# A change to a kernel

A Trainium2 kernel in Tile for eight cores. Each change is traced through the code before it is run; then its result is given, and at the end why.

## The inputs

From the reference program:

~~~python
D_MODEL = 1024
BATCH = 1
SEQ = 256
DEPTH = 2
N_META = 16
Q_BLOCK = 128
ROPE_THETA = 500000.0
RMS_EPS = 1e-6
MLA_HEADS = 8
MLA_NOPE = 64
MLA_ROPE = 32
MLA_V = 64
MLA_Q_RANK = 384
MLA_KV_RANK = 256
DIFF_HEADS = 4
DIFF_DH = 64
DIFF_ROPE = DIFF_DH // 4
D_FF = -(-(8 * D_MODEL) // (3 * 256)) * 256
COL_Q_LAT = MLA_Q_RANK
COL_KV_LAT = MLA_KV_RANK
COL_K_ROPE = MLA_ROPE
COL_DIFF_Q = DIFF_HEADS * 2 * DIFF_DH
COL_DIFF_K = DIFF_HEADS * 2 * DIFF_DH
COL_DIFF_V = DIFF_HEADS * 2 * DIFF_DH
COL_GATE_A = D_MODEL
COL_GATE_B = D_MODEL
IN_COLS = COL_Q_LAT + COL_KV_LAT + COL_K_ROPE + COL_DIFF_Q + COL_DIFF_K + COL_DIFF_V + COL_GATE_A + COL_GATE_B
kernel_name = "hybrid_mla_diffattn_gated_block"
_drawn_inputs = setup_float32
def setup_float32(seed: int = 0) -> dict:
    key = jax.random.key(0)
    ks = jax.random.split(key, 20)
    f32 = jnp.float32
    def w(k, shape, fan_in):
        return jax.random.normal(k, shape, f32) * (fan_in ** -0.5)
    def gain(k, shape):
        return 1.0 + 0.02 * jax.random.normal(k, shape, f32)
    return {
        "x": jax.random.normal(ks[0], (BATCH, SEQ, D_MODEL), f32),
        "meta_tokens": jax.random.normal(ks[1], (N_META, D_MODEL), f32),
        "norm_mix_pre": gain(ks[2], (DEPTH, D_MODEL)),
        "norm_mix_post": gain(ks[3], (DEPTH, D_MODEL)),
        "norm_ffn_pre": gain(ks[4], (DEPTH, D_MODEL)),
        "norm_ffn_post": gain(ks[5], (DEPTH, D_MODEL)),
        "w_in": w(ks[6], (DEPTH, D_MODEL, IN_COLS), D_MODEL),
        "mla_q_norm": gain(ks[7], (DEPTH, MLA_Q_RANK)),
        "mla_kv_norm": gain(ks[8], (DEPTH, MLA_KV_RANK)),
        "mla_w_uq": w(ks[9], (DEPTH, MLA_Q_RANK, MLA_HEADS * (MLA_NOPE + MLA_ROPE)), MLA_Q_RANK),
        "mla_w_ukv": w(ks[10], (DEPTH, MLA_KV_RANK, MLA_HEADS * (MLA_NOPE + MLA_V)), MLA_KV_RANK),
        "w_o_mla": w(ks[11], (DEPTH, MLA_HEADS * MLA_V, D_MODEL), MLA_HEADS * MLA_V),
        "diff_lambda": 0.1 * jax.random.normal(ks[12], (DEPTH, 4, DIFF_DH), f32),
        "diff_subln": gain(ks[13], (DEPTH, 2 * DIFF_DH)),
        "w_o_diff": w(ks[14], (DEPTH, DIFF_HEADS * 2 * DIFF_DH, D_MODEL), DIFF_HEADS * 2 * DIFF_DH),
        "w_out": w(ks[15], (DEPTH, D_MODEL, D_MODEL), D_MODEL),
        "w_gate_up": w(ks[16], (DEPTH, D_MODEL, 2 * D_FF), D_MODEL),
        "w_down": w(ks[17], (DEPTH, D_FF, D_MODEL), D_FF),
    }
def setup_float32(seed=0):
    import zlib
    import numpy as np
    out = dict(_drawn_inputs(seed))
    spreads = {}
    factors = {'norm_ffn_post': 3.379,
     'mla_q_norm': 8.0,
     'mla_kv_norm': 7.302,
     'diff_lambda': 8.0,
     'diff_subln': 7.788}
    for name, (base, spread) in spreads.items():
        noise = np.random.default_rng([zlib.crc32(name.encode()), seed]).standard_normal(out[name].shape)
        drawn = base * np.exp(spread * noise) if base else spread * noise
        out[name] = __import__('jax').numpy.asarray(drawn.astype(out[name].dtype))
    for name, factor in factors.items():
        out[name] = (out[name] * factor).astype(out[name].dtype)
    return out
def setup_inputs():
    return {k: jnp.asarray(v).astype(jnp.bfloat16) for k, v in setup_float32(0).items()}
~~~

## The kernel

This version passes the check below. Parts that the changes do not touch are left out, as marked.

~~~python
import math
import numpy as np
import ml_dtypes
import concourse.bass as bass
from concourse import mybir
F16 = mybir.dt.float16
BF = mybir.dt.bfloat16
F32 = mybir.dt.float32
ACT = mybir.ActivationFunctionType
ALU = mybir.AluOpType
AX = mybir.AxisListType
NCORES = 8
T = 272
TS = 34
D = 1024
NC8 = 8
EPS = 1e-6
# ... lines 18 to 20 left out
KEYS = [(0, 102), (102, 204), (204, 272)]
# ... lines 22 to 26 left out
        "w_down": (None, c, None),
    }
def _rope(length, rot):
# ... lines 30 to 36 stand in the diff
    t = {}
    sel = np.zeros((8, 50, TS), np.float32)
    for r in range(8):
        for i in range(TS):
            tok = TS * r + i
            if r == 0:
                sel[r, (34 + tok) if tok < 16 else (tok - 16), i] = 1
# ... lines 44 to 49 left out
    rotd = np.zeros((128, 128), np.float32)
    for s in range(2):
        for m in range(8):
            rotd[64 * s + m + 8, 64 * s + m] = -1
            rotd[64 * s + m, 64 * s + m + 8] = 1
    rotm = np.zeros((128, 96), np.float32)
    for m in range(16):
# ... lines 57 to 68 stand in the diff
    for s in range(2):
        for hh in range(2):
            rd[64 * s + 8 * hh:64 * s + 8 * hh + 8, 0] = cd.T
            rd[64 * s + 8 * hh:64 * s + 8 * hh + 8, 1] = sd.T
    h[:, :, H_RK:H_RK + 544] = rd.reshape(128, 544)
    rm = np.zeros((128, 2, T))
# ... lines 75 to 95 left out
def kernel(tc, ins, outs):
# ... lines 97 to 101 left out
    tab = {k: nc.inline_tensor(v, name="tab_" + k) for k, v in _tables().items()}
    head = pid // 2
    par = pid % 2
    parv = pidv % 2
    part = pidt % 2
    x0 = nc.s_assert_within(pid * 34 - ((pid + 7) // 8) * 16, 0, 222,
                            skip_runtime_bounds_check_because="0 on core 0, else 34 * pid - 16 with pid <= 7")
    L2 = range(2)
    ENG = mybir.EngineType
    with tc.sbuf_pool(name="persist", bufs=1) as P, \
            tc.sbuf_pool(name="work", bufs=1) as W, \
            tc.psum_pool(name="ps", bufs=8) as PS:
        def psum(dt=F32):
            return PS.tile([128, 512 if dt == F32 else 1024], dt, name="ps_t", tag="p")
        hg = [[P.tile([128, 8, 4, TS], F16, name=f"hg{l}{f}") for f in L2] for l in L2]
        latg = [P.tile([128, 8, 6, TS], F16, name=f"latg{l}") for l in L2]
        gtg = [P.tile([128, 8, 2, TS], F16, name=f"gtg{l}") for l in L2]
        odg = [P.tile([128, 8, TS], F16, name=f"odg{l}") for l in L2]
        oag = [P.tile([128, 4, TS], F16, name=f"oag{l}") for l in L2]
        h2g = [[P.tile([128, 8, 4, TS], F16, name=f"h2g{l}{f}") for f in L2] for l in L2]
        ffg = [[P.tile([128, 8, 4, TS], F16, name=f"ffg{l}{f}") for f in L2] for l in L2]
        fing = P.tile([TS, 8, D], BF, name="fing")
        rT = P.tile([128, 8, TS], F32, name="rT")
        xm = P.tile([50, D], BF, name="xm")
        sel = P.tile([50, TS], BF, name="sel")
        tabb = P.tile([128, B_END], BF, name="tabb")
        tabh = P.tile([128, H_END], F16, name="tabh")
        tabm = P.tile([128, 224], F16, name="tabm")
        ropek = P.tile([96, 2, TS], F16, name="ropek")
        identf = P.tile([128, 128], F32, name="identf")
        growa = P.tile([16, 128], BF, name="growa")
        growb = P.tile([60, 128], BF, name="growb")
        lamr = P.tile([128, 2, 4, 64], BF, name="lamr")
# ... lines 135 to 142 left out
        for i, nm in enumerate(["norm_mix_post", "norm_ffn_pre", "norm_ffn_post"]):
            nc.gpsimd.dma_start(out=growb[16 * i:16 * i + 16, :], in_=ins[nm].rearrange("l (c p) -> (l c) p", p=128))
        nc.gpsimd.dma_start(out=growb[58:60, :], in_=ins["diff_subln"][:, :])
        state = {"gate": None}
        def dma(dst, src):
            i = nc.sync.dma_start(out=dst, in_=src)
            if state["gate"] is not None:
                tc.add_manual_dep(i.ins, state["gate"].ins.name, mybir.DependencyInfo(
                    mybir.DependencyClass.Sync, mybir.DependencyReason.DATA), reason="exchange first")
            return i
        wt = {}
# ... lines 154 to 158 left out
        def load_lat(l):
            w = wtile("lat", [128, 8, 672])
            for f in range(2):
                dma(w[:, 4 * f:4 * f + 4], win(l)[:, 4 * f:4 * f + 4, 0:672])
        def load_df(l, gs):
            if 0 in gs:
                wtile("df", [128, 3, 8, 128])
            for g in gs:
                dma(wt["df"][:, g], win(l)[:, :, bass.ds(head * 128 + (672 + 512 * g), 128)])
        def load_ukv(l):
            dma(wtile("uq", [128, 3, 96])[:], ins["mla_w_uq"][l].rearrange("(k p) n -> p k n", p=128))
            dma(wtile("kv", [128, 2, 128])[:], ins["mla_w_ukv"][l].rearrange("(k p) n -> p k n", p=128))
        def load_gate(l):
            w = wtile("gt", [128, 8, 256])
            dma(w[:], win(l)[:, :, bass.ds(pid * 256 + 2208, 256)])
        def load_wod(l):
            w = wtile("od", [128, 4, D])
            for f in range(2):
                dma(w[:, 2 * f:2 * f + 2], ins["w_o_diff"][l].rearrange("(h d) n -> d h n", d=128)[:, 2 * f:2 * f + 2])
        def load_woa(l):
            w = wtile("oa", [128, 4, D])
            for f in range(2):
                dma(w[:, 2 * f:2 * f + 2], ins["w_o_mla"][l].rearrange("(q a) n -> q a n", a=4)[:, 2 * f:2 * f + 2])
        def load_out(l):
            w = wtile("out", [128, 8, D])
            for f in range(4):
                dma(w[:, 2 * f:2 * f + 2], ins["w_out"][l].rearrange("(k p) n -> p k n", p=128)[:, 2 * f:2 * f + 2])
        def load_gu(l):
            w = wtile("gu", [128, 2, 8, 352])
            src = ins["w_gate_up"][l].rearrange("(k p) n -> p k n", p=128)
            for g in range(2):
                for f in range(2):
                    dma(w[:, g, 4 * f:4 * f + 4], src[:, 4 * f:4 * f + 4, bass.ds(pid * 352 + 2816 * g, 352)])
        def load_dn(l):
            w = wtile("dn", [128, 3, D])
            dma(w[:, 0:2], ins["w_down"][l, 0:256].rearrange("(k p) n -> p k n", p=128))
            dma(w[0:96, 2], ins["w_down"][l, 256:352])
# ... lines 196 to 198 left out
        EPSI = {n * EPS: i for i, n in enumerate([1024, 384, 128])}
        epst = P.tile([128, 4], F32, name="epst")
        for e, i in EPSI.items():
            nc.vector.memset(epst[:, i:i + 1], e)
        onesb = P.tile([128, 128], BF, name="onesb")
        nc.vector.memset(onesb[:], 1.0)
        ones15 = P.tile([128, 128], BF, name="ones15")
        nc.vector.memset(ones15[:], 1.5)
        identb = tabb[:, B_ID:B_ID + 128]
        tri = tabb[:, B_TRI:B_TRI + 102]
# ... lines 209 to 216 stand in the diff
        rm2 = tabh[0:96, H_RM:H_RM + 544].rearrange("p (a t) -> p a t", a=2)
        gains = P.tile([128, 64], F32, name="gains")
        glat = P.tile([128, 2, 5], F32, name="glat")
        gsub = P.tile([128, 2], F32, name="gsub")
        nlam = P.tile([128, 2], F32, name="nlam")
        lam_init = [0.8 - 0.6 * math.exp(-0.3 * l) for l in L2]
        def g(i, l):
            return gains[:, 16 * i + 8 * l:16 * i + 8 * l + 8]
        def bc(ap2, n):
            return ap2.unsqueeze(2).to_broadcast([128, ap2.shape[1], n])
        def bcm(ap2, n):
            return ap2.unsqueeze(1).to_broadcast([ap2.shape[0], n, ap2.shape[1]])
        def twice(ap2):
            return bcm(ap2, 2)
        def late_constants():
# ... lines 232 to 252 left out
        with tc.collective(replica_groups=[list(range(NCORES))], shared_outs=shared, sems=21) as cc:
            sems = list(cc.sems)
            def send(dst, src, rearrange=None, repeat=None, **sizes):
                s = sems.pop(0)
                inc = cc.remote_dma_broadcast_einops(dst, src, remote_sem=s, repeat=repeat, rearrange=rearrange,
                                                     sizes=sizes or None)
                trig = cc.last_trigger
                cc.wait_inc(s, inc, acquire=[dst], expected_ns=2500)
                return getattr(trig, "ins", trig)
# ... lines 262 to 269 stand in the diff
                ss = psum()
                n = sum(a.shape[1] for a in srcs) // width
                i = 0
                sqs = []
                for j, a in enumerate(srcs):
# ... lines 275 to 280 stand in the diff
                                         start=(i == 0), stop=(i == n - 1))
                        i += 1
                return ss
            def rstd(ss, n, name, width=TS):
                r = W.tile([128, width], F32, name="rstd_" + name)
                rsqrt(r[:], ss[:, 0:width], n * EPS)
                return r
            def pre_norm(gi, l):
                ss = sumsq([rT[:].rearrange("p c t -> p (c t)")], "h")
# ... lines 290 to 295 stand in the diff
                h, rg, rs = pre_norm(gi, l)
                for f in range(2):
                    c = slice(4 * f, 4 * f + 4)
                    nc.vector.tensor_tensor(h[:, c], rg[:, c], bcm(rs[:], 4), op=ALU.mult)
                    trig = send(dst[f][:], h[:, c, :], repeat="R p c t -> S p R c t")
                return h, trig
            def add_residual(ps, gi, l):
                ss = sumsq([p[:, 0:136] for p in ps], "m")
                mg = W.tile([128, 8, TS], F32, name="mg")
                for f in range(2):
# ... lines 306 to 422 stand in the diff
                    projq(qp, wdf[:, 0], range(4, 8))
# ... lines 424 to 441 stand in the diff
                                         start=(k == 0), stop=(k == 2))
                    nc.gpsimd.tensor_copy(out=kT[64:96, :].rearrange("p (r t) -> p r t", t=TS), in_=lg[64:96, :, 5, :])
                    for i in range(4):
                        b, s = i // 2, i % 2
                        ext = 136 * (b + 1)
                        lq = qz[:, s, 68 * b:68 * b + 68]
                        sp = psum()
                        nc.tensor.matmul(sp[0:68, ext - 136:ext], lhsT=identb[0:68, 0:68], rhs=mdif, start=True, stop=False)
                        nc.tensor.matmul(sp[0:68, ext - 136:ext], lhsT=lq, rhs=kd[:, ext - 136:ext], start=False, stop=True)
                        if b:
                            nc.tensor.matmul(sp[0:68, 0:136], lhsT=lq, rhs=kd[:, 0:136], start=True, stop=True)
# ... lines 453 to 483 stand in the diff
                            for s in range(2):
                                nc.tensor.matmul(ptp[b][0:68, 68 * c:68 * c + 68],
# ... lines 486 to 521 stand in the diff
                        n = b - a
                        pta = psum()
                        for c in range(i + 1):
                            ca, cb = KEYS[c]
                            nc.tensor.matmul(pta[0:cb - ca, c * n:c * n + n],
                                             lhsT=pa_[0:n, i, ca:cb], rhs=dga[0:n, i, 0:n], start=True, stop=True)
                        nc.vector.tensor_copy(out=ptt[0:102, offs[i]:offs[i] + min(i + 1, 2) * n],
# ... lines 529 to 536 stand in the diff
                            ca, cb = KEYS[c]
                            nc.tensor.matmul(oap[0:64, a:b], lhsT=va[0:cb - ca, c],
                                             rhs=ptt[0:cb - ca, offs[i] + c * n:offs[i] + c * n + n],
                                             start=(c == 0), stop=(c == i))
                    nc.vector.scalar_tensor_tensor(
# ... lines 542 to 573 stand in the diff
                        for a in range(4):
                            nc.tensor.matmul(pas[c // 4][:, c % 4 * TS:c % 4 * TS + TS],
                                             lhsT=wt["oa"][:, a, c * 128:c * 128 + 128],
                                             rhs=oag[l][:, a], start=(a == 0), stop=(a == 3))
                    mix = [psum(), psum()]
                    for f in range(2):
                        c = slice(4 * f, 4 * f + 4)
                        nc.vector.tensor_tensor(ya[:, c], gg[:, c], pas[f][:, 0:136].rearrange(
                            "p (c t) -> p c t", t=TS), op=ALU.mult)
                        nc.vector.tensor_tensor(y[:, c], ya[:, c], yb[:, c], op=ALU.add)
                        for m in range(8):
                            for k in range(4 * f, 4 * f + 4):
# ... lines 586 to 604 stand in the diff
                            nc.tensor.matmul(ps[0:b - a, 0:T], lhsT=wgu[:, g_, k, a:b], rhs=h2l[k // 4][:, :, k % 4, :],
                                             start=(k == 0), stop=(k == 7))
                    gps = [psum() for _ in range(3)]
                    for f in range(2):
                        for m in range(3):
                            gu(gps[m], 0, m, range(4 * f, 4 * f + 4))
# ... lines 611 to 625 left out
                    for f in range(2):
                        fp = W.tile([128, 8, 4, TS], F16, name=f"part{f}")
                        pps = [psum() for _ in range(4)]
                        for ms in ([0, 1], [2]):
                            for c in range(4):
                                for m in ms:
                                    n = MS[m][1] - MS[m][0]
                                    cc_ = (4 * f + c) * 128
                                    nc.tensor.matmul(pps[c][:, 0:T], lhsT=wdn[0:n, m, cc_:cc_ + 128], rhs=fT[0:n, m],
                                                     start=(m == 0), stop=(m == 2))
                        for c in range(4):
                            s_ = pps[c][:, 0:T].rearrange("p (s t) -> p s t", t=TS)
                            if c % 2:
                                last = nc.scalar.copy(out=fp[:, :, c, :], in_=s_)
# ... lines 640 to 664 stand in the diff
~~~

## The check

Each version is built for the chip and then run in the instruction-level simulator with its race detector on. The run must end, and the outputs must be finite and agree with the reference within bounds. A version can fail by a data race, a semaphore race, a deadlock, NaN or inf, wrong values, a read of memory that it has not written, or a refusal by the build. The simulator fills memory that was never written with NaN and refuses most reads of bytes that still belong to an earlier tile. Tile gives a tile its slot at its first write; tiles of one tag take their slots in the order in which the code first writes them, while other ready work may be reordered; a deadlock over slots is found when the kernel is built. The race detector takes semaphore waits and drains, with what follows from them, as order. Queue order serves between TensorE's matmuls and transposes, except in the row-tile case below; on another engine it does not order a compute instruction's write after an earlier compute instruction's read, whatever the distance. It also counts as data races, when nothing orders them, two engines on one PSUM bank and 32-partition quadrant, reads included; two matmuls from different row tiles of one tiling mode into one bank and quadrant; and two Pool instructions in which different Q7 cores both read or both write the same 16 partitions, the cores being counted from each operand's start partition. A wait on an engine's compute instruction covers its earlier compute instructions. Most reads of SBUF or PSUM bytes last written under another tensor's name are refused, padding included.

## Change 1, to the kernel above

~~~diff
--- before.py
+++ after.py
@@ -30,7 +30,7 @@
     inv = 500000.0 ** (-np.arange(0, rot, 2, dtype=np.float64) / rot)
     ang = np.arange(length, dtype=np.float64)[:, None] * inv[None, :]
     return np.cos(ang), np.sin(ang)
-H_ROTD, H_I0, H_I1, H_R0, H_R1, H_RK, H_RQ, H_RM, H_END = np.cumsum([0, 128, 128, 128, 128, 128, 544, 272, 544])
+H_ROTD, H_RK, H_RQ, H_RM, H_END = np.cumsum([0, 128, 544, 272, 544])
 B_ID, B_TRI, B_DIF, B_END = np.cumsum([0, 128, 102, 136])
 def _tables():
     f16, bf = np.float16, ml_dtypes.bfloat16
@@ -57,12 +57,7 @@
         rotm[64 + m + 16, 64 + m] = -1
         rotm[64 + m, 64 + m + 16] = 1
     eye = np.eye(128)
-    low = (np.arange(128) < 64).astype(np.float32)[:, None]
     h[:, :, H_ROTD:H_ROTD + 128] = rotd
-    h[:, :, H_I0:H_I0 + 128] = eye * low
-    h[:, :, H_I1:H_I1 + 128] = eye * (1 - low)
-    h[:, :, H_R0:H_R0 + 128] = rotd * low
-    h[:, :, H_R1:H_R1 + 128] = rotd * (1 - low)
     t["tabm"] = np.concatenate([eye, rotm], 1).astype(f16)
     rd = np.zeros((128, 2, T))
     rd[:, 0] = 1
@@ -209,8 +204,16 @@
         mdif = tabb[0:68, B_DIF:B_DIF + 136]
         identh = tabm[:, 0:128]
         rotd = tabh[:, H_ROTD:H_ROTD + 128]
-        qi = [tabh[:, a:a + 128] for a in (H_I0, H_I1)]
-        qr = [tabh[:, a:a + 128] for a in (H_R0, H_R1)]
+        qhalf = P.tile([128, 2, 2, 128], F16, name="qhalf")
+        nc.gpsimd.memset(qhalf[:], 0.0)
+        qi = [qhalf[:, 0, f] for f in L2]
+        qr = [qhalf[:, 1, f] for f in L2]
+        warm_src = P.tile([128, 512], BF, name="warm_src")
+        nc.vector.memset(warm_src[:], 0.0)
+        def warm(n, cols=512):
+            wp = psum()
+            for _ in range(n):
+                nc.tensor.matmul(wp[:, 0:cols], lhsT=warm_src[:, 0:128], rhs=warm_src[:, 0:cols], start=True, stop=True)
         rotm = tabm[0:96, 128:224]
         rk2 = tabh[:, H_RK:H_RK + 544].rearrange("p (a t) -> p a t", a=2)
         rq2 = tabh[:, H_RQ:H_RQ + 272].rearrange("p (a t) -> p a t", a=2)
@@ -262,8 +265,8 @@
             def rsqrt(dst, src, eps):
                 n = src.shape[1]
                 t = W.tile([128, 136], F32, name="rsq_ln", bufs=2)
-                state["ln"] = nc.scalar.activation(t[:, 0:n], src, ACT.Ln, bias=epst[:, EPSI[eps]:EPSI[eps] + 1])
-                nc.scalar.activation(dst, t[:, 0:n], ACT.Exp, scale=-0.5)
+                nc.scalar.activation(t[:, 0:n], src, ACT.Ln, bias=epst[:, EPSI[eps]:EPSI[eps] + 1])
+                state["ln"] = nc.scalar.activation(dst, t[:, 0:n], ACT.Exp, scale=-0.5)
             def gate_on(i):
                 state["gate"] = i
             def sumsq(srcs, name, width=TS):
@@ -275,6 +278,8 @@
                     sq = W.tile([128, a.shape[1]], BF, name=f"sq_{name}{j}")
                     nc.scalar.activation(sq[:], a, ACT.Square)
                     sqs.append(sq)
+                if name == "m":
+                    warm(1)
                 for sq in sqs:
                     for c in range(sq.shape[1] // width):
                         nc.tensor.matmul(ss[:, 0:width], lhsT=onesb[:], rhs=sq[:, c * width:(c + 1) * width],
@@ -290,6 +295,7 @@
                 rg = W.tile([128, 8, TS], F32, name="rg")
                 nc.vector.tensor_tensor(rg[:], rT[:], bc(g(gi, l), TS), op=ALU.mult)
                 rs = rstd(ss, 1024, "h")
+                warm(1)
                 h = W.tile([128, 8, TS], F16, name="hloc")
                 return h, rg, rs
             def norm_send(gi, l, dst):
@@ -306,117 +312,126 @@
                     nc.vector.tensor_tensor(mg[:, 4 * f:4 * f + 4], ps[f][:, 0:136].rearrange("p (c t) -> p c t", t=TS),
                                             bc(g(gi, l)[:, 4 * f:4 * f + 4], TS), op=ALU.mult)
                 rs = rstd(ss, 1024, "m")
+                warm(4)
                 mn = W.tile([128, 8, TS], F32, name="mn")
                 nc.vector.tensor_tensor(mn[:], mg[:], bcm(rs[:], 8), op=ALU.mult)
                 nc.vector.tensor_tensor(rT[:], rT[:], mn[:], op=ALU.add)
-            xps = psum()
-            for c in range(8):
-                nc.tensor.matmul(xps[:, c * TS:(c + 1) * TS], lhsT=xm[:, c * 128:(c + 1) * 128], rhs=sel[:],
-                                 start=True, stop=True)
-            nc.vector.tensor_copy(out=rT[:].rearrange("p c t -> p (c t)"), in_=xps[:, 0:T])
-            gpa = psum(BF)
-            nc.tensor.transpose(gpa[:, 0:16], growa[:], identb[0:16, 0:16])
-            nc.vector.tensor_scalar(gains[:, 0:16], gpa[:, 0:16], 32.0, None, op0=ALU.mult)
-            for l in L2:
-                h, _ = norm_send(0, l, hg[l])
-                hgl = hg[l]
-                if l == 0:
+            with tc.manual_schedule(engines={ENG.PE, ENG.Activation, ENG.DVE}):
+                warm(6)
+                xps = psum()
+                for c in range(8):
+                    nc.tensor.matmul(xps[:, c * TS:(c + 1) * TS], lhsT=xm[:, c * 128:(c + 1) * 128], rhs=sel[:],
+                                     start=True, stop=True)
+                nc.vector.tensor_copy(out=rT[:].rearrange("p c t -> p (c t)"), in_=xps[:, 0:T])
+                gpa = psum(BF)
+                nc.tensor.transpose(gpa[:, 0:16], growa[:], identb[0:16, 0:16])
+                nc.vector.tensor_scalar(gains[:, 0:16], gpa[:, 0:16], 32.0, None, op0=ALU.mult)
+                warm(1)
+                for l in L2:
+                    h, _ = norm_send(0, l, hg[l])
+                    hgl = hg[l]
+                    if l == 0:
+                        gate_on(state["ln"])
+                        load_df(0, [0, 1])
+                    wlat = wt["lat"]
+                    lp, kp = psum(), psum()
+                    for m in range(5):
+                        for k in range(8):
+                            nc.tensor.matmul(lp[:, m * TS:(m + 1) * TS], lhsT=wlat[:, k, m * 128:(m + 1) * 128],
+                                             rhs=h[:, k], start=(k == 0), stop=(k == 7))
+                    for k in range(8):
+                        nc.tensor.matmul(kp[64:96, 0:TS], lhsT=wlat[:, k, 640:672], rhs=h[:, k],
+                                         start=(k == 0), stop=(k == 7))
+                    if l == 0:
+                        late_constants()
+                        for f in range(2):
+                            p = slice(64 * f, 64 * f + 64)
+                            nc.gpsimd.tensor_copy(out=qi[f][p], in_=identh[p])
+                            nc.gpsimd.tensor_copy(out=qr[f][p], in_=rotd[p])
+                    lsq = W.tile([128, 5 * TS], BF, name="lsq")
+                    nc.scalar.activation(lsq[:], lp[:, 0:5 * TS], ACT.Square)
+                    kab = W.tile([96, 2, TS], F16, name="kab")
+                    nc.vector.tensor_tensor(kab[64:96], twice(kp[64:96, 0:TS]), ropek[64:96], op=ALU.mult)
+                    lgn = W.tile([128, 5, TS], F32, name="lgn")
+                    nc.vector.tensor_tensor(lgn[:], lp[:, 0:5 * TS].rearrange("p (c t) -> p c t", t=TS),
+                                            bc(glat[:, l], TS), op=ALU.mult)
+                    lss = psum()
+                    for c in range(3):
+                        nc.tensor.matmul(lss[:, 0:TS], lhsT=onesb[:], rhs=lsq[:, c * TS:(c + 1) * TS],
+                                         start=(c == 0), stop=(c == 2))
+                    for c in range(2):
+                        nc.tensor.matmul(lss[:, TS:2 * TS], lhsT=ones15[:], rhs=lsq[:, (3 + c) * TS:(4 + c) * TS],
+                                         start=(c == 0), stop=(c == 1))
+                    warm(1)
+                    krp = psum()
+                    nc.tensor.matmul(krp[64:96, 0:TS], lhsT=identh[64:96, 64:96], rhs=kab[64:96, 0], start=True, stop=False)
+                    nc.tensor.matmul(krp[64:96, 0:TS], lhsT=rotm[64:96, 64:96], rhs=kab[64:96, 1], start=False, stop=True)
+                    warm(3)
+                    lat = W.tile([128, 6, TS], F16, name="lat")
+                    nc.gpsimd.memset(lat[:, 5, :], 0.0)
+                    rql = W.tile([128, 2 * TS], F32, name="rql")
+                    rsqrt(rql[:], lss[:, 0:2 * TS], 384 * EPS)
+                    nc.scalar.copy(out=lat[64:96, 5], in_=krp[64:96, 0:TS])
+                    nc.vector.tensor_tensor(lat[:, 0:3], lgn[:, 0:3], bcm(rql[:, 0:TS], 3), op=ALU.mult)
+                    nc.vector.tensor_tensor(lat[:, 3:5], lgn[:, 3:5], bcm(rql[:, TS:], 2), op=ALU.mult)
+                    send(latg[l][:], lat[:], repeat="R p c t -> S p R c t")
                     gate_on(state["ln"])
-                    load_df(0, [0, 1])
-                    nc.sync.dma_start(out=tabh[:], in_=tab["tabh"][bass.ds(par, 1)].rearrange("o p f -> (o p) f"))
-                wlat = wt["lat"]
-                lp, kp = psum(), psum()
-                for m in range(5):
-                    for k in range(8):
-                        nc.tensor.matmul(lp[:, m * TS:(m + 1) * TS], lhsT=wlat[:, k, m * 128:(m + 1) * 128],
-                                         rhs=h[:, k], start=(k == 0), stop=(k == 7))
-                for k in range(8):
-                    nc.tensor.matmul(kp[64:96, 0:TS], lhsT=wlat[:, k, 640:672], rhs=h[:, k],
-                                     start=(k == 0), stop=(k == 7))
-                if l == 0:
-                    late_constants()
-                lsq = W.tile([128, 5 * TS], BF, name="lsq")
-                nc.scalar.activation(lsq[:], lp[:, 0:5 * TS], ACT.Square)
-                kab = W.tile([96, 2, TS], F16, name="kab")
-                nc.vector.tensor_tensor(kab[64:96], twice(kp[64:96, 0:TS]), ropek[64:96], op=ALU.mult)
-                lgn = W.tile([128, 5, TS], F32, name="lgn")
-                nc.vector.tensor_tensor(lgn[:], lp[:, 0:5 * TS].rearrange("p (c t) -> p c t", t=TS),
-                                        bc(glat[:, l], TS), op=ALU.mult)
-                lss = psum()
-                for c in range(3):
-                    nc.tensor.matmul(lss[:, 0:TS], lhsT=onesb[:], rhs=lsq[:, c * TS:(c + 1) * TS],
-                                     start=(c == 0), stop=(c == 2))
-                for c in range(2):
-                    nc.tensor.matmul(lss[:, TS:2 * TS], lhsT=ones15[:], rhs=lsq[:, (3 + c) * TS:(4 + c) * TS],
-                                     start=(c == 0), stop=(c == 1))
-                krp = psum()
-                nc.tensor.matmul(krp[64:96, 0:TS], lhsT=identh[64:96, 64:96], rhs=kab[64:96, 0], start=True, stop=False)
-                nc.tensor.matmul(krp[64:96, 0:TS], lhsT=rotm[64:96, 64:96], rhs=kab[64:96, 1], start=False, stop=True)
-                lat = W.tile([128, 6, TS], F16, name="lat")
-                nc.gpsimd.memset(lat[:, 5, :], 0.0)
-                rql = W.tile([128, 2 * TS], F32, name="rql")
-                rsqrt(rql[:], lss[:, 0:2 * TS], 384 * EPS)
-                nc.scalar.copy(out=lat[64:96, 5], in_=krp[64:96, 0:TS])
-                nc.vector.tensor_tensor(lat[:, 0:3], lgn[:, 0:3], bcm(rql[:, 0:TS], 3), op=ALU.mult)
-                nc.vector.tensor_tensor(lat[:, 3:5], lgn[:, 3:5], bcm(rql[:, TS:], 2), op=ALU.mult)
-                send(latg[l][:], lat[:], repeat="R p c t -> S p R c t")
-                gate_on(state["ln"])
-                if l == 0:
-                    load_df(0, [2])
-                    load_ukv(0)
-                    nc.gpsimd.dma_start(out=lamr[:], in_=ins["diff_lambda"].rearrange("l a d -> (l a d)").partition_broadcast(128))
-                    load_gate(0)
-                    load_wod(0)
-                    load_woa(0)
-                    load_out(0)
-                else:
-                    load_woa(1)
-                    load_out(1)
-                wdf, wgt = wt["df"], wt["gt"]
-                def hk(k):
-                    return hgl[k // 4][:, :, k % 4, :]
-                def proj(ps, w, ks):
-                    for k in ks:
-                        nc.tensor.matmul(ps[:, 0:T], lhsT=w[:, k], rhs=hk(k), start=(k == 0), stop=(k == 7))
-                def projq(ps, w, ks):
-                    for k in ks:
-                        nc.tensor.matmul(
-                            ps[:, 0:136], lhsT=w[:, k],
-                            rhs=hgl[k // 4].rearrange("p (i s) c t -> p i s c t", s=2)[:, :, bass.ds(part, 1), k % 4, :],
-                            start=(k == 0), stop=(k == 7))
-                lg = latg[l]
-                nm = W.tile([68, 4], F32, name="nm_d")
-                dn = W.tile([68, 4], F32, name="dn_d")
-                rdn = W.tile([68, 4], F32, name="rdn_d")
-                pe_ = W.tile([68, 4, T], F16, name="pe_d")
-                dg = W.tile([68, 4, 68], F16, name="dg_d")
-                pt = W.tile([68, 6, 68], F16, name="pt_d")
-                qab = W.tile([128, 2, 136], F16, name="qab")
-                kab2 = W.tile([128, 2, T], F16, name="kab2")
-                qz = W.tile([128, 2, 136], F16, name="qz")
-                kd = W.tile([128, T], F16, name="kd")
-                vT = W.tile([128, T], F16, name="vT")
-                vd = W.tile([68, 4, 128], F16, name="vd")
-                gm = W.tile([128, 2, T], F32, name="gm2")
-                gmf = gm[:].rearrange("p j t -> p (j t)")
-                gs = W.tile([128, 8, 2, TS], F16, name="gs")
-                kT = W.tile([128, T], F16, name="kT")
-                qab3 = W.tile([96, 2, T], F16, name="qab3")
-                vaT = W.tile([128, T], F16, name="vaT")
-                qT = W.tile([96, T], F16, name="qT")
-                va = W.tile([128, 3, 64], F16, name="va")
-                nma = W.tile([102, 3], F32, name="nm_a")
-                dna = W.tile([102, 3], F32, name="dn_a")
-                rda = W.tile([102, 3], F32, name="rd_a")
-                pa_ = W.tile([102, 3, T], F16, name="pe_a")
-                dga = W.tile([102, 3, 102], F16, name="dg_a")
-                ptt = W.tile([102, 512], F16, name="pt_a")
-                sqd = W.tile([128, 136], BF, name="sqd")
-                rsd = W.tile([128, 136], F32, name="rsd")
-                oT = W.tile([64, 8, TS], F16, name="oT")
-                od = W.tile([128, 4, 2, TS], F16, name="od")
-                nc.gpsimd.memset(od[:], 0.0)
-                with tc.manual_schedule(engines={ENG.PE, ENG.Activation, ENG.DVE}):
+                    if l == 0:
+                        dma(tabh[:], tab["tabh"][bass.ds(par, 1)].rearrange("o p f -> (o p) f"))
+                        load_df(0, [2])
+                        load_ukv(0)
+                        dma(lamr[:], ins["diff_lambda"].rearrange("l a d -> (l a d)").partition_broadcast(128))
+                        load_gate(0)
+                        load_wod(0)
+                        load_woa(0)
+                        load_out(0)
+                    else:
+                        load_woa(1)
+                        load_out(1)
+                    wdf, wgt = wt["df"], wt["gt"]
+                    def hk(k):
+                        return hgl[k // 4][:, :, k % 4, :]
+                    def proj(ps, w, ks):
+                        for k in ks:
+                            nc.tensor.matmul(ps[:, 0:T], lhsT=w[:, k], rhs=hk(k), start=(k == 0), stop=(k == 7))
+                    def projq(ps, w, ks):
+                        for k in ks:
+                            nc.tensor.matmul(
+                                ps[:, 0:136], lhsT=w[:, k],
+                                rhs=hgl[k // 4].rearrange("p (i s) c t -> p i s c t", s=2)[:, :, bass.ds(part, 1), k % 4, :],
+                                start=(k == 0), stop=(k == 7))
+                    lg = latg[l]
+                    nm = W.tile([68, 4], F32, name="nm_d")
+                    dn = W.tile([68, 4], F32, name="dn_d")
+                    rdn = W.tile([68, 4], F32, name="rdn_d")
+                    pe_ = W.tile([68, 4, T], F16, name="pe_d")
+                    dg = W.tile([68, 4, 68], F16, name="dg_d")
+                    pt = W.tile([68, 6, 68], F16, name="pt_d")
+                    qab = W.tile([128, 2, 136], F16, name="qab")
+                    kab2 = W.tile([128, 2, T], F16, name="kab2")
+                    qz = W.tile([128, 2, 136], F16, name="qz")
+                    kd = W.tile([128, T], F16, name="kd")
+                    vT = W.tile([128, T], F16, name="vT")
+                    vd = W.tile([68, 4, 128], F16, name="vd")
+                    gm = W.tile([128, 2, T], F32, name="gm2")
+                    gmf = gm[:].rearrange("p j t -> p (j t)")
+                    gs = W.tile([128, 8, 2, TS], F16, name="gs")
+                    kT = W.tile([128, T], F16, name="kT")
+                    qab3 = W.tile([96, 2, T], F16, name="qab3")
+                    vaT = W.tile([128, T], F16, name="vaT")
+                    qT = W.tile([96, T], F16, name="qT")
+                    va = W.tile([128, 3, 64], F16, name="va")
+                    nma = W.tile([102, 3], F32, name="nm_a")
+                    dna = W.tile([102, 3], F32, name="dn_a")
+                    rda = W.tile([102, 3], F32, name="rd_a")
+                    pa_ = W.tile([102, 3, T], F16, name="pe_a")
+                    dga = W.tile([102, 3, 102], F16, name="dg_a")
+                    ptt = W.tile([102, 512], F16, name="pt_a")
+                    sqd = W.tile([128, 136], BF, name="sqd")
+                    rsd = W.tile([128, 136], F32, name="rsd")
+                    oT = W.tile([64, 8, TS], F16, name="oT")
+                    od = W.tile([128, 4, 2, TS], F16, name="od")
+                    nc.gpsimd.memset(od[:], 0.0)
                     qp, kps, vps = psum(), psum(), psum()
                     projq(qp, wdf[:, 0], range(4))
                     proj(kps, wdf[:, 1], range(4))
@@ -424,18 +439,21 @@
                     nc.vector.tensor_tensor(qab[:], twice(qp[:, 0:136]), rq2, op=ALU.mult)
                     proj(kps, wdf[:, 1], range(4, 8))
                     nc.vector.tensor_tensor(kab2[:], twice(kps[:, 0:T]), rk2, op=ALU.mult)
+                    proj(vps, wdf[:, 2], range(2))
                     qzp = psum()
                     for s in range(2):
                         nc.tensor.matmul(qzp[:, 136 * s:136 * s + 136], lhsT=qi[s], rhs=qab[:, 0], start=True, stop=False)
                         nc.tensor.matmul(qzp[:, 136 * s:136 * s + 136], lhsT=qr[s], rhs=qab[:, 1], start=False, stop=True)
                     nc.scalar.copy(out=qz[:].rearrange("p s t -> p (s t)"), in_=qzp[:, 0:272])
-                    proj(vps, wdf[:, 2], range(6))
+                    proj(vps, wdf[:, 2], range(2, 4))
                     kdp = psum()
                     nc.tensor.matmul(kdp[:, 0:T], lhsT=identh, rhs=kab2[:, 0], start=True, stop=False)
                     nc.tensor.matmul(kdp[:, 0:T], lhsT=rotd, rhs=kab2[:, 1], start=False, stop=True)
                     nc.scalar.copy(out=kd[:], in_=kdp[:, 0:T])
-                    proj(vps, wdf[:, 2], range(6, 8))
-                    nc.vector.tensor_copy(out=vT[:], in_=vps[:, 0:T])
+                    proj(vps, wdf[:, 2], range(4, 8))
+                    nc.scalar.copy(out=vT[:], in_=vps[:, 0:T])
+                    if l == 0:
+                        lambdas()
                     qa, ka = psum(), psum()
                     for k in range(3):
                         nc.tensor.matmul(qa[0:96, 0:T], lhsT=wt["uq"][:, k], rhs=lg[:, :, k, :],
@@ -453,31 +471,28 @@
                         nc.vector.tensor_reduce(nm[:, i:i + 1], sp[0:68, 0:ext], axis=AX.X, op=ALU.max, negate=True)
                         nc.scalar.activation(pe_[:, i, 0:ext], sp[0:68, 0:ext], ACT.Exp, bias=nm[:, i:i + 1],
                                              accum_out=dn[:, i:i + 1])
+                        if i == 1:
+                            nc.vector.tensor_tensor(qab3[:], twice(qa[0:96, 0:T]), rm2, op=ALU.mult)
                     for k in range(2):
                         nc.tensor.matmul(ka[:, 0:T], lhsT=wt["kv"][:, k], rhs=lg[:, :, 3 + k, :],
                                          start=(k == 0), stop=(k == 1))
-                    nc.vector.tensor_tensor(qab3[:], twice(qa[0:96, 0:T]), rm2, op=ALU.mult)
                     vtp = psum(F16)
                     for c in range(4):
                         nc.tensor.transpose(vtp[0:68, 128 * c:128 * c + 128], vT[:, 68 * c:68 * c + 68], identh)
-                    gp0 = psum()
-                    proj(gp0, wgt[:, :, 0:128], range(4))
-                    if l == 0:
-                        lambdas()
-                    for b in range(2):
-                        nc.vector.reciprocal(rdn[:, 2 * b:2 * b + 2], dn[:, 2 * b:2 * b + 2])
-                        nc.gpsimd.tensor_scalar(dg[:, 2 * b], identh[0:68, 0:68], rdn[:, 2 * b:2 * b + 1], None, op0=ALU.mult)
-                        nc.vector.tensor_scalar(dg[:, 2 * b + 1], identh[0:68, 0:68], rdn[:, 2 * b + 1:2 * b + 2],
-                                                nlam[0:68, l:l + 1], op0=ALU.mult, op1=ALU.mult)
-                        if b == 0:
-                            nc.vector.tensor_copy(out=vd[:, 0:2], in_=vtp[0:68, 0:256].rearrange("p (c f) -> p c f", c=2))
-                    nc.scalar.copy(out=vaT[64:128, :], in_=ka[64:128, 0:T])
-                    nc.scalar.copy(out=kT[0:64, :], in_=ka[0:64, 0:T])
-                    nc.vector.tensor_copy(out=vd[:, 2:4], in_=vtp[0:68, 256:512].rearrange("p (c f) -> p c f", c=2))
                     qtp = psum()
                     nc.tensor.matmul(qtp[0:96, 0:T], lhsT=identh[0:96, 0:96], rhs=qab3[:, 0], start=True, stop=False)
                     nc.tensor.matmul(qtp[0:96, 0:T], lhsT=rotm, rhs=qab3[:, 1], start=False, stop=True)
                     nc.scalar.copy(out=qT[:], in_=qtp[0:96, 0:T])
+                    nc.scalar.copy(out=kT[0:64, :], in_=ka[0:64, 0:T])
+                    gp0 = psum()
+                    proj(gp0, wgt[:, :, 0:128], range(8))
+                    for b in range(2):
+                        nc.vector.reciprocal(rdn[:, 2 * b:2 * b + 2], dn[:, 2 * b:2 * b + 2])
+                        nc.vector.tensor_scalar(dg[:, 2 * b], identh[0:68, 0:68], rdn[:, 2 * b:2 * b + 1], None, op0=ALU.mult)
+                        nc.vector.tensor_scalar(dg[:, 2 * b + 1], identh[0:68, 0:68], rdn[:, 2 * b + 1:2 * b + 2],
+                                                nlam[0:68, l:l + 1], op0=ALU.mult, op1=ALU.mult)
+                    nc.scalar.copy(out=vd[:, 0:2], in_=vtp[0:68, 0:256].rearrange("p (c f) -> p c f", c=2))
+                    nc.scalar.copy(out=vd[:, 2:4], in_=vtp[0:68, 256:512].rearrange("p (c f) -> p c f", c=2))
                     ptp = [psum(), psum()]
                     for b in range(2):
                         for c in range(2 * b + 2):
@@ -486,36 +501,45 @@
                                                  lhsT=pe_[:, 2 * b + s, 68 * c:68 * c + 68], rhs=dg[:, 2 * b + s],
                                                  start=(s == 0), stop=(s == 1))
                     nc.vector.tensor_copy(out=pt[:, 0:2].rearrange("p c t -> p (c t)"), in_=ptp[0][0:68, 0:136])
-                    nc.vector.tensor_copy(out=pt[:, 2:6].rearrange("p c t -> p (c t)"), in_=ptp[1][0:68, 0:272])
-                    vtp2 = psum(F16)
-                    for c, (a, b) in enumerate(KEYS):
-                        nc.tensor.transpose(vtp2[0:b - a, 64 * c:64 * c + 64], vaT[64:128, a:b], identh[64:128, 64:128])
+                    sps = []
                     for i, (a, b) in enumerate(KEYS):
                         n = b - a
                         sp = psum()
+                        sps.append(sp)
                         nc.tensor.matmul(sp[0:n, a:b], lhsT=identb[0:n, 0:n], rhs=tri[0:n, 0:n], start=True, stop=False)
                         nc.tensor.matmul(sp[0:n, a:b], lhsT=qT[:, a:b], rhs=kT[0:96, a:b], start=False, stop=True)
                         if a:
                             nc.tensor.matmul(sp[0:n, 0:a], lhsT=qT[:, a:b], rhs=kT[0:96, 0:a], start=True, stop=True)
-                        nc.vector.tensor_reduce(nma[0:n, i:i + 1], sp[0:n, 0:b], axis=AX.X, op=ALU.max, negate=True)
-                        nc.scalar.activation(pa_[0:n, i, 0:b], sp[0:n, 0:b], ACT.Exp, bias=nma[0:n, i:i + 1],
-                                             accum_out=dna[0:n, i:i + 1])
+                    nc.vector.tensor_copy(out=pt[:, 2:6].rearrange("p c t -> p (c t)"), in_=ptp[1][0:68, 0:272])
+                    nc.scalar.copy(out=vaT[64:128, :], in_=ka[64:128, 0:T])
                     odp = psum()
                     for b in range(2):
                         for c in range(2 * b + 2):
                             nc.tensor.matmul(odp[:, 68 * b:68 * b + 68], lhsT=vd[:, c], rhs=pt[:, 2 * b + c],
                                              start=(c == 0), stop=(c == 2 * b + 1))
-                    nc.scalar.activation(sqd[:], odp[:, 0:136], ACT.Square)
+                    for i, (a, b) in enumerate(KEYS):
+                        n, sp = b - a, sps[i]
+                        nc.vector.tensor_reduce(nma[0:n, i:i + 1], sp[0:n, 0:b], axis=AX.X, op=ALU.max, negate=True)
+                        nc.scalar.activation(pa_[0:n, i, 0:b], sp[0:n, 0:b], ACT.Exp, bias=nma[0:n, i:i + 1],
+                                             accum_out=dna[0:n, i:i + 1])
+                        if i == 0:
+                            nc.scalar.activation(sqd[:], odp[:, 0:136], ACT.Square)
+                    vtp2 = psum(F16)
+                    for c, (a, b) in enumerate(KEYS):
+                        nc.tensor.transpose(vtp2[0:b - a, 64 * c:64 * c + 64], vaT[64:128, a:b], identh[64:128, 64:128])
+                    gp1 = psum()
+                    proj(gp1, wgt[:, :, 128:256], range(4))
+                    ssd = psum()
+                    nc.tensor.matmul(ssd[:, 0:136], lhsT=onesb[:], rhs=sqd[:], start=True, stop=True)
+                    proj(gp1, wgt[:, :, 128:256], range(4, 8))
+                    rsqrt(rsd[:], ssd[:, 0:136], 128 * EPS)
                     nc.vector.tensor_copy(out=va[0:102, 0:2], in_=vtp2[0:102, 0:128].rearrange("p (c f) -> p c f", c=2))
                     nc.vector.tensor_copy(out=va[0:68, 2], in_=vtp2[0:68, 128:192])
-                    proj(gp0, wgt[:, :, 0:128], range(4, 8))
-                    ssd = psum()
-                    nc.tensor.matmul(ssd[:, 0:136], lhsT=onesb[:], rhs=sqd[:], start=True, stop=True)
-                    rsqrt(rsd[:], ssd[:, 0:136], 128 * EPS)
                     for i, (a, b) in enumerate(KEYS):
                         n = b - a
                         nc.vector.reciprocal(rda[0:n, i:i + 1], dna[0:n, i:i + 1])
                         nc.vector.tensor_scalar(dga[0:n, i, 0:n], identh[0:n, 0:n], rda[0:n, i:i + 1], None, op0=ALU.mult)
+                    nc.vector.tensor_scalar(gm[:, 0], gp0[:, 0:T], -44.0, None, op0=ALU.max)
                     offs = [0, 102, 306]
                     oap = psum()
                     for i, (a, b) in enumerate(KEYS):
@@ -529,8 +553,6 @@
                                               in_=pta[0:102, 0:min(i + 1, 2) * n])
                         if i == 2:
                             nc.scalar.copy(out=ptt[0:68, 442:510], in_=pta[0:68, 136:204])
-                    gp1 = psum()
-                    proj(gp1, wgt[:, :, 128:256], range(8))
                     for i, (a, b) in enumerate(KEYS):
                         n = b - a
                         for c in range(i + 1):
@@ -542,32 +564,30 @@
                         od[:, :, bass.ds(parv, 1), :], odp[:, 0:136].rearrange("p (i t) -> p i t", t=TS), gsub[:, l:l + 1],
                         rsd[:].rearrange("p (i t) -> p i t", t=TS), op0=ALU.mult, op1=ALU.mult)
                     send(odg[l][:], od[:].rearrange("p i s t -> p (i s) t"), rearrange="R p S t -> S p R t")
-                    last = nc.vector.tensor_copy(out=oT[:].rearrange("p s t -> p (s t)"), in_=oap[0:64, 0:T])
-                    send(oag[l][:], oT[:], rearrange="R (p a) S t -> S (R p) a t", a=4)
-                    nc.vector.tensor_scalar(gm[:, 0], gp0[:, 0:T], -44.0, None, op0=ALU.max)
                     nc.vector.tensor_scalar(gm[:, 1], gp1[:, 0:T], -44.0, None, op0=ALU.max)
                     nc.scalar.activation(gmf, gmf, ACT.Exp, scale=-1.0)
                     nc.scalar.activation(gmf, gmf, ACT.Ln, bias=1.0)
-                    nc.scalar.activation(gs[:].rearrange("p s j t -> p j s t"),
-                                         gm[:].rearrange("p j (s t) -> p j s t", t=TS), ACT.Exp, scale=-1.0)
+                    last = nc.scalar.activation(gs[:].rearrange("p s j t -> p j s t"),
+                                                gm[:].rearrange("p j (s t) -> p j s t", t=TS), ACT.Exp, scale=-1.0)
+                    nc.vector.tensor_copy(out=oT[:].rearrange("p s t -> p (s t)"), in_=oap[0:64, 0:T])
+                    send(oag[l][:], oT[:], rearrange="R (p a) S t -> S (R p) a t", a=4)
                     send(gtg[l][:], gs[:], rearrange="R p S j t -> S p R j t")
-                gate_on(last)
-                load_gu(l)
-                load_dn(l)
-                if l == 1:
-                    dma(identf[:], tab["identf"][:, :])
-                gg = gtg[l][:].rearrange("p r j t -> p (r j) t")
-                ods = W.tile([128, 4, TS], F16, name="ods")
-                nc.vector.tensor_tensor(ods[:], odg[l][:, 0::2, :], odg[l][:, 1::2, :], op=ALU.add)
-                pb = psum()
-                for c in range(8):
-                    for hd in range(4):
-                        nc.tensor.matmul(pb[:, c * TS:c * TS + TS], lhsT=wt["od"][:, hd, c * 128:c * 128 + 128],
-                                         rhs=ods[:, hd], start=(hd == 0), stop=(hd == 3))
-                yb = W.tile([128, 8, TS], F32, name="yb")
-                ya = W.tile([128, 8, TS], F32, name="ya")
-                y = W.tile([128, 8, TS], F16, name="y")
-                with tc.manual_schedule(engines={ENG.PE, ENG.DVE}):
+                    gate_on(last)
+                    load_gu(l)
+                    load_dn(l)
+                    if l == 1:
+                        dma(identf[:], tab["identf"][:, :])
+                    gg = gtg[l][:].rearrange("p r j t -> p (r j) t")
+                    ods = W.tile([128, 4, TS], F16, name="ods")
+                    nc.vector.tensor_tensor(ods[:], odg[l][:, 0::2, :], odg[l][:, 1::2, :], op=ALU.add)
+                    pb = psum()
+                    for c in range(8):
+                        for hd in range(4):
+                            nc.tensor.matmul(pb[:, c * TS:c * TS + TS], lhsT=wt["od"][:, hd, c * 128:c * 128 + 128],
+                                             rhs=ods[:, hd], start=(hd == 0), stop=(hd == 3))
+                    yb = W.tile([128, 8, TS], F32, name="yb")
+                    ya = W.tile([128, 8, TS], F32, name="ya")
+                    y = W.tile([128, 8, TS], F16, name="y")
                     nc.vector.tensor_tensor(yb[:], gg[:, 8:16], pb[:, 0:T].rearrange("p (c t) -> p c t", t=TS), op=ALU.mult)
                     pas = [psum(), psum()]
                     for c in range(8):
@@ -586,19 +606,19 @@
                                 nc.tensor.matmul(mix[m // 4][:, m % 4 * TS:m % 4 * TS + TS],
                                                  lhsT=wt["out"][:, k, m * 128:m * 128 + 128],
                                                  rhs=y[:, k], start=(k == 0 and m % 4 == 0), stop=(k == 7 and m % 4 == 3))
-                add_residual(mix, 1, l)
-                norm_send(2, l, h2g[l])
-                if l == 0:
-                    gate_on(state["ln"])
-                    load_lat(1)
-                    load_df(1, [0, 1, 2])
-                    load_ukv(1)
-                h2l = h2g[l]
-                wgu, wdn = wt["gu"], wt["dn"]
-                fT = W.tile([128, 3, T], F16, name="fT")
-                MS = [(0, 128), (128, 256), (256, 352)]
-                sgs = []
-                with tc.manual_schedule(engines={ENG.PE, ENG.Activation, ENG.DVE}):
+                    add_residual(mix, 1, l)
+                    norm_send(2, l, h2g[l])
+                    if l == 0:
+                        gate_on(state["ln"])
+                        load_lat(1)
+                        load_df(1, [0, 1, 2])
+                        load_ukv(1)
+                    h2l = h2g[l]
+                    warm(3)
+                    wgu, wdn = wt["gu"], wt["dn"]
+                    fT = W.tile([128, 3, T], F16, name="fT")
+                    MS = [(0, 128), (128, 256), (256, 352)]
+                    sgs = []
                     def gu(ps, g_, m, ks):
                         a, b = MS[m]
                         for k in ks:
@@ -640,25 +660,22 @@
                             else:
                                 nc.vector.tensor_copy(out=fp[:, :, c, :], in_=s_)
                         send(ffg[l][f][:], fp[:], rearrange="R p S c t -> S p R c t")
-                if l == 0:
-                    gate_on(last)
-                    load_gate(1)
-                    load_wod(1)
-                fs = [psum(), psum()]
-                for f in range(2):
-                    for r in range(8):
-                        nc.tensor.matmul(fs[f][:, 0:136], lhsT=identh,
-                                         rhs=ffg[l][f][:, r].rearrange("p c t -> p (c t)"), start=(r == 0), stop=(r == 7))
-                add_residual(fs, 3, l)
-            fin = P.tile([TS, D], BF, name="fin")
-            for hf in range(2):
-                tp = psum()
-                for c in range(4):
-                    nc.tensor.transpose(tp[0:TS, c * 128:(c + 1) * 128], rT[:, hf * 4 + c, :], identf[:])
-                if hf:
-                    nc.scalar.copy(out=fin[:, 512:1024], in_=tp[0:TS, :])
-                else:
-                    nc.vector.tensor_copy(out=fin[:, 0:512], in_=tp[0:TS, :])
-            send(fing[:], fin[:], repeat="R p f -> S p R f")
+                    if l == 0:
+                        gate_on(last)
+                        load_gate(1)
+                        load_wod(1)
+                    fs = [psum(), psum()]
+                    for f in range(2):
+                        for r in range(8):
+                            nc.tensor.matmul(fs[f][:, 0:136], lhsT=identh,
+                                             rhs=ffg[l][f][:, r].rearrange("p c t -> p (c t)"), start=(r == 0), stop=(r == 7))
+                    add_residual(fs, 3, l)
+                fin = P.tile([TS, D], BF, name="fin")
+                tp = [psum(), psum()]
+                for c in range(8):
+                    nc.tensor.transpose(tp[c // 4][0:TS, c % 4 * 128:c % 4 * 128 + 128], rT[:, c, :], identf[:])
+                nc.vector.tensor_copy(out=fin[:, 0:512], in_=tp[0][0:TS, :])
+                nc.scalar.copy(out=fin[:, 512:1024], in_=tp[1][0:TS, :])
+                send(fing[:], fin[:], repeat="R p f -> S p R f")
             nc.sync.dma_start(out=out[0, 18:256, :].rearrange("(r t) f -> t r f", t=TS), in_=fing[:, 1:8, :])
             nc.scalar.dma_start(out=out[0, 0:18, :], in_=fing[16:34, 0, :])
~~~

### Trace

1. The diff, hunk by hunk.
 - H offsets: H_I0, H_I1, H_R0, H_R1 go; `tabh` is H_END = 128+544+272+544 = 1488 columns wide.
 - `_tables`: the four masked blocks and `low` go.
 - Constants: new persist tiles `qhalf` [128,2,2,128] F16 and `warm_src` [128,512] BF; `qi`, `qr` become views of `qhalf`; `warm` takes one bank of tag "p".
 - `rsqrt`: `state["ln"]` now names the Exp.
 - `sumsq`, `pre_norm`, `add_residual`: `warm` calls.
 - Main body: one manual schedule over PE, Activation and DVE; the `tabh` load moves; new Pool copies into `qi`, `qr`; `lamr` goes through `dma`.
 - Attention: split `proj(vps…)`, ScalarE evacuations, `sps` list, odp and gp1 moved.
 - Tail: two `tp` banks for the final transposes.

2. Table widths. Before, rotd sat at 0 and H_RK at 640; now H_RK = 128, H_RQ = 672, H_RM = 944, H_END = 1488. The views `H_RK + 544`, `H_RQ + 272`, `H_RM + 544` meet end to end at 672, 944 and 1488. No printed line still names a removed offset. This closes.

3. Do the new halves hold the same numbers? The old H_I0 was `eye * low`, rows 0 to 63 of the identity; H_R0 was `rotd * low`. The new code zeroes `qhalf` and copies `p = slice(64 * f, 64 * f + 64)`: f=0 rows 0 to 63, f=1 rows 64 to 127. `qi[f]` is `qhalf[:, 0, f]`, `qr[f]` is `qhalf[:, 1, f]`, both [128,128]. In value the construction equals the old one, provided the sources hold their data when read.

4. Who writes those sources first? `qi[f][p]` reads `identh[p]`, which is `tabm[:, 0:128]`. The load of `tabm` is in lines left out; `rotm` and `identh` from that tile serve `krp` in the same place of the passing version, before any other printed load of it, so its bytes arrive earlier. `qr[f][p]` reads `rotd[p]`, and `rotd = tabh[:, H_ROTD:H_ROTD + 128]`. That is another tile, and its writer has to be found separately.

5. The writers of `tabh`. Before, the printed one is `nc.sync.dma_start(out=tabh[:], in_=tab["tabh"][bass.ds(par, 1)]...)` right after `load_df(0, [0, 1])`, ahead of the `lp` matmuls and ahead of `late_constants()`. The diff deletes that line. The replacement, `dma(tabh[:], tab["tabh"][bass.ds(par, 1)]...)`, stands under the third `if l == 0:`, after `send(latg[l][:], lat[:], ...)` and `gate_on(state["ln"])`.

6. Order for l = 0: norm_send; `load_df(0, [0, 1])`; `lp` and `kp` matmuls; `late_constants()`; f=0 copies rows 0 to 63 of `identh`, then of `rotd`; f=1 copies rows 64 to 127 of each; then lsq, lss, krp, lat, the send; only then the `tabh` load. So both reads of `rotd` come before the tile's first printed write. For l = 1 the block is not run again, so `qr` is never refilled.

7. Can the scheduler put the load ahead? Dependencies come from access history in code order: the copy reads `tabh` with no earlier writer, and the later DMA is a write after that read, so it must wait for the copy. The load is moreover gated by `state["gate"]`, the Exp of the latent rsqrt, with `DependencyClass.Sync`. Reordering cannot turn the write into a producer. Lines 135 to 142 and 232 to 252 are left out; the printed whole-tile load in the passing version is what fed `rk2`, `rq2` and `rotd`, and nothing printed indicates a second one.

8. Consequence. 2 copies of 64 × 128 F16 elements read bytes of `tabh` with no data under that name; the simulator fills unwritten memory with NaN and the tile has no slot by a write. Were the read let through, NaN would enter `qzp` via `lhsT=qr[s]` and then `qz`. The read itself comes first.

9. Pool write overlap: does `memset(qhalf[:])` race with the copies? For f=1 the operand starts at partition 64, so cores are counted from there: core 0 writes 64 to 79, which core 4 wrote in the memset. The Trainium skill says consecutive Pool instructions are no barrier between the Q7 cores, so a wait is needed. Tile tracks the write after write on `qhalf`, but whether it emits a wait for one Pool instruction after another is not settled by a printed line. It stays a possible secondary fault.

10. PSUM slots with tag "p", 8 banks. At the three `sps` banks the live tiles are ka (vaT is copied later), gp0, ptp[1] and sps: 6; odp makes 7. The `ptp[1]` and `ka` copies precede odp's matmuls in code and depend on nothing after them, so vtp2, gp1 and ssd find banks as the `sps` drain: before ssd the live ones are gp0, odp, vtp2, gp1. No cycle shows.

11. Warm matmuls: `warm_src` is memset on VectorE at the top, before `warm(6)`; 512 BF columns give 512 fp32 outputs, one bank, each with start and stop set. The bank is its own tile with no reader, so it closes.

12. `lamr`: loaded after the gate, before `lambdas()` at the `vT` copy. `late_constants` ran ahead of that load in the passing version too, in the same order, so this move brings no early read. `tp` uses 4 × 128 = 512 columns per bank, and `fin` is written as [0:512] and [512:1024]. Both fit.

13. Weighing. The read of `rotd` ahead of the only printed load of `tabh` holds on every schedule; the Pool overlap is merely possible, and NaN would be downstream. The forecast is a failure through a read of memory never written.

Verdict before the run: it reads memory that it has not written, or goes out of bounds (chance of passing: 4 in 100).

### Result

The version read memory that it had not written, or went out of bounds.

~~~text
concourse.bass_interp.WorkerFailure: Worker process crashed during simulation: 3 (exit code 1), 4 (exit code 1), 5 (exit code 1), 7 (exit code 1), 8 (exit code 1)
Worker 3 raised RuntimeError: Attempt to read data for sbuf tensor tabh_134 (id: 31) accessed memory that's uninitialized
(The other workers' errors are in this exception's `raised`, and on stderr.)
~~~

## Trying a fix

Steps 6 to 8 found it: `tabh_134` (id 31) in worker 3's message is `tabh`, read as `rotd[p]` before its load. Moving the copies below `dma(tabh[:], ...)` keeps the late load. Issuing them on VectorE, whose `qab` needs `tabh` anyway, also removes step 9's Pool overlap.

~~~diff
--- before.py
+++ after.py
@@ -345,8 +345,4 @@
                     if l == 0:
                         late_constants()
-                        for f in range(2):
-                            p = slice(64 * f, 64 * f + 64)
-                            nc.gpsimd.tensor_copy(out=qi[f][p], in_=identh[p])
-                            nc.gpsimd.tensor_copy(out=qr[f][p], in_=rotd[p])
                     lsq = W.tile([128, 5 * TS], BF, name="lsq")
                     nc.scalar.activation(lsq[:], lp[:, 0:5 * TS], ACT.Square)
@@ -379,4 +375,8 @@
                     if l == 0:
                         dma(tabh[:], tab["tabh"][bass.ds(par, 1)].rearrange("o p f -> (o p) f"))
+                        for f in range(2):
+                            p = slice(64 * f, 64 * f + 64)
+                            nc.vector.tensor_copy(out=qi[f][p], in_=identh[p])
+                            nc.vector.tensor_copy(out=qr[f][p], in_=rotd[p])
                         load_df(0, [2])
                         load_ukv(0)
~~~

The load now precedes both reads of `rotd` in code, so the copies wait for it, and the `qzp` matmuls wait for the copies. The load depends only on an earlier Exp, so VectorE's manual order forms no cycle. No tile or PSUM bank is added. The remaining risk is a second fault hidden by the early stop: a read of `tabh` in the left-out lines of `late_constants`, or a race among the moved evacuations. Chance of passing: 82 in 100.

The patched version passed the check.

The run confirms that copies placed after the `tabh` load read written bytes. The patch cures the fault and keeps the late load. It gives up having Pool make the four copies: they now stand in VectorE's manual order ahead of `qab`, which reads `tabh` too. The run does not show that the engine change was needed, since step 9 left that overlap open. The patched version was not run on a chip.

## Why change 1 failed

The deciding rule is the check's refusal of a read of unwritten bytes. Tile derives dependencies from access history, so a load that stands later in the code can only be made to follow the copy, never to feed it. Before the change, the masked blocks came inside the table itself, and its load stood ahead of every printed read of it.

By the code, a read that was let through on a chip would fill `qr` with whatever those SBUF bytes held, and both layers' rotated queries would depend on them.

The trace in hindsight. The forecast was right; steps 5 to 8 decided it. Step 8's remark that "the tile has no slot by a write" was not what stopped the version: it built and ran, and the stop came at a read of uninitialized memory. Step 8's two copies of 64 × 128 elements recount correctly, as do step 2's offsets 128, 672, 944 and 1488. Steps 4, 5, 7 and 12 lean on left-out lines for `tabm`, `tabh` and `late_constants()`; the result bears out steps 5 and 7 for `tabh`. Step 9's doubt concerns the Pool memset of `qhalf` and the Pool copy at partition 64. The patched version makes that copy on VectorE, so its pass does not answer the doubt, and the failing version stopped on another fault. Step 10's finding of no slot cycle is borne out: the failing version and the patched version both build.

To carry over. When a change moves a table's load later, or adds a copy that reads a view of that table, resolve the view to its tile and check that the load stands before every read of the tile in code order, because Tile makes a producer only of an earlier write.
